# A change to a kernel

A Trainium2 kernel in raw Bass. Each change is traced through the code before it is run; then its result is given, and at the end why.

## The inputs

From the reference program:

~~~python
D_MODEL = 1024
BATCH = 1
SEQ = 256
DEPTH = 2
LRU_WIDTH = D_MODEL // 2
LRU_HEADS = 8
LRU_HEAD_DIM = LRU_WIDTH // LRU_HEADS
CONV_WIDTH = 4
LRU_C = 8.0
RWKV_WIDTH = D_MODEL // 2
RWKV_HEAD_DIM = 64
RWKV_HEADS = RWKV_WIDTH // RWKV_HEAD_DIM
DECAY_LORA = 64
AAA_LORA = 64
GATE_LORA = 128
RWKV_IN = 3 * RWKV_WIDTH + DECAY_LORA + AAA_LORA + GATE_LORA
EVEN_IN = 2 * LRU_WIDTH + RWKV_IN
GN_EPS = 64e-5
DIFF_HEAD_DIM = 64
DIFF_HEADS = D_MODEL // (2 * DIFF_HEAD_DIM)
DIFF_V_DIM = 2 * DIFF_HEAD_DIM
QKV_DIM = 2 * DIFF_HEADS * 2 * DIFF_HEAD_DIM + DIFF_HEADS * DIFF_V_DIM
ROPE_DIM = DIFF_HEAD_DIM // 4
ROPE_THETA = 500000.0
Q_BLOCK = 128
FFN_DIM = 2816
N_EXPERTS = 8
TOP_K = 2
EXPERT_DIM = 3584
RMS_EPS = 1e-6
F32 = jnp.float32
HEAD_DIM = 64
H_MLA = 8
H_MOBA = 8
MLA_WIDTH = H_MLA * HEAD_DIM
MOBA_WIDTH = H_MOBA * HEAD_DIM
D_MIX = MLA_WIDTH + MOBA_WIDTH
Q_LORA = 256
KV_LORA = 128
NOPE_DIM = 64
ROPE_DIM_2 = 32
V_DIM = HEAD_DIM
QK_DIM = NOPE_DIM + ROPE_DIM_2
def setup_inputs(seed=0):
    out = dict(first_inputs(seed))
    for name, value in second_inputs(seed + 1).items():
        if name != "x":
            out[name + "_2"] = value
    return out
def setup_inputs(seed=0):
    import zlib
    import numpy as np
    out = dict(_drawn_inputs(seed))
    spreads = {}
    factors = {'e_gate_a_b': 8.0,
     'e_gate_x_b': 8.0,
     'e_k_k': 5.003,
     'e_k_a': 2.867,
     'e_gn_w': 3.784,
     'e_gn_b': 3.861,
     'o_k_norm': 3.204,
     'o_lambda_q1': 2.719,
     'o_subln': 4.035,
     'norm_g_2': 8.0,
     'b_ada_2': 8.0,
     'mla_q_norm_g_2': 8.0,
     'mla_w_uq_2': 2.847,
     'mla_kv_norm_g_2': 8.0,
     'mla_q_g_2': 8.0,
     'mla_k_g_2': 8.0,
     'moba_q_g_2': 8.0,
     'moba_k_g_2': 8.0,
     'rel_bias_2': 4.944}
    for name, (base, spread) in spreads.items():
        noise = np.random.default_rng([zlib.crc32(name.encode()), seed]).standard_normal(out[name].shape)
        drawn = base * np.exp(spread * noise) if base else spread * noise
        out[name] = __import__('jax').numpy.asarray(drawn.astype(out[name].dtype))
    for name, factor in factors.items():
        out[name] = (out[name] * factor).astype(out[name].dtype)
    return out
~~~

## The kernel

This version passes the check below. Parts that the changes do not touch are left out, as marked.

~~~python
import math
from contextlib import ExitStack
import numpy as np
import concourse.bass as bass
from concourse import mybir
F32 = mybir.dt.float32
F32R = mybir.dt.float32r
I32 = mybir.dt.int32
U32 = mybir.dt.uint32
ALU = mybir.AluOpType
ACT = mybir.ActivationFunctionType
AX = mybir.AxisListType.X
P = 128
T = 256
TT = T // P
D = 1024
KD = D // P
BANK = 512
W = 512
NC4 = W // P
HALF = 64
# ... lines 22 to 27 left out
E_CHUNKS = [1024, 1024, 1024, 512]
# ... lines 29 to 50 left out
MASKED = -1e30
TWO_PI = 2.0 * math.pi
DEPTH2 = 2
def const_tables():
# ... lines 55 to 72 stand in the diff
    parts["count8"] = np.broadcast_to(np.arange(8)[None, :], (P, 8))
    f1 = 500000.0 ** (-np.arange(0, 16, 2, dtype=np.float32) / np.float32(16))
    f2 = 10000.0 ** (-np.arange(0, 16, dtype=np.float32) / np.float32(16))
    parts["freq1"] = np.broadcast_to(f1[None, :], (P, 8))
    parts["freq2"] = np.broadcast_to(f2[None, :], (P, 16))
    at, where = 0, {}
    for name, a in parts.items():
        where[name] = (at, a.shape[1])
        at += a.shape[1]
    table = np.concatenate([np.asarray(a, np.float32) for a in parts.values()], 1)
    return np.ascontiguousarray(table), where
BIAS_ROW = 384
def bucket_table():
    dist = np.arange(T)
    nf = np.maximum(dist, 1).astype(np.float32)
    large = 16 + (np.log(nf / np.float32(16)) / np.float32(math.log(4096 / 16))
                  * np.float32(16)).astype(np.int32)
    bucket = np.where(dist < 16, dist, np.minimum(large, 31))
    out = np.zeros((32, BIAS_ROW), np.float32)
# ... lines 92 to 96 left out
CONSTS, WHERE = const_tables()
NCONST = CONSTS.shape[1]
# ... lines 99 to 101 left out
        self.bank = []
        self.index = {}
    def add(self, name, who, bank=None):
        self.index[name] = len(self.by)
        self.bank.append(len(self.by) % 8 if bank is None else bank)
        self.by.append(who)
    def emptied_before(self, i):
        earlier = [j for j in range(i) if self.bank[j] == self.bank[i]]
# ... lines 110 to 116 left out
LEVELS = (2, 4, 8, 16, 32)
# ... lines 118 to 122 left out
def make_plan():
    plan = Plan()
    add = plan.add
# ... lines 126 to 133 left out
    for c in W_IN_ORDER:
# ... lines 135 to 142 left out
                add(("gate_g", u), "a")
            for u in range(2):
                add(("key_norm", u), "v")
# ... lines 146 to 156 stand in the diff
        add(("by_token", u), "a")
    for s in LEVELS:
        for g in range(4):
            add(("U", s, g), "a")
        for g in range(4):
            add(("dY", s, g), "v")
            if s < LEVELS[-1]:
                add(("dX", s, g), "v")
    add("bias", "a")
    for tt in range(TT):
        add(("ZV", tt), "a")
        add(("OV", tt), "a")
    for c in range(4):
        if c:
            add(("Z", c), "v")
        add(("SA", c), "v")
        if c < 3:
            add(("dS", c), "v")
        add(("O", c), "a")
    for u in range(2):
        add(("OT", u), "v")
    row("w_out", 0)
    norm("ffn", 0)
    row("w_out", 1)
    norm("ffn", 1)
    last = len(FFN_CHUNKS) - 1
# ... lines 183 to 303 left out
class Halves:
# ... lines 305 to 311 left out
        self.before = []
# ... lines 313 to 316 left out
    def place_next(self):
        pair = self.ring[self.turn % len(self.ring)]
# ... lines 319 to 323 left out
    def add(self, name, dims, src, fill, split=True):
        self.index[name] = len(self.rows)
        self.rows.append((name, dims, src, fill if not split else None))
        if split:
            self.place_next()
            self.split.append(name)
            if fill is None:
                self.firsts += 1
            self.used[name] = ("fill", fill) if fill is not None else ("half", self.firsts)
    def over_k(self, name, w, c0, n, fill):
        for j in range(2):
            src = w[j * W:(j + 1) * W, c0:c0 + n].rearrange("(k p) n -> p k n", p=P)
            self.add(name + (j,), [KD // 2, n], src, fill if j else None)
def make_halves(I):
# ... lines 338 to 346 left out
    for c in range(len(FFN_CHUNKS) + 1):
# ... lines 348 to 350 left out
        for n in range(2 if c else 0):
            at, pw = FFN_CHUNKS[c - 1]
            src = I["e_ffn_down"][0][at:at + pw, n * BANK:(n + 1) * BANK]
# ... lines 354 to 358 left out
    for j in range(2):
        for c in range(2):
            src = I["o_w_o"][0][j * W:(j + 1) * W, c * BANK:(c + 1) * BANK].rearrange("(k p) n -> p k n", p=P)
            halves.add(("w_o", c, j), [KD // 2, BANK], src, ("w_o", c, TT - 1) if j else None)
    for l in range(DEPTH2):
        halves.place(Z_PAIRS + BASE_PAIRS)
        for c in Z_ORDER:
            c0, n = (0, HEAD0) if c == 0 else (HEAD0 + (c - 1) * BANK, BANK)
# ... lines 367 to 373 left out
        for j in (1, 0):
            for c in range(2):
                src = I["w_out_2"][l][j * W:(j + 1) * W, c * BANK:(c + 1) * BANK].rearrange("(k p) n -> p k n", p=P)
# ... lines 377 to 386 left out
for _half, _rows in enumerate((PARAM_ROWS, PARAM_ROWS_2)):
# ... lines 388 to 407 left out
class Chain:
    def __init__(self, eng, own):
        self.eng, self.own, self.made = eng, own, {}
    def __call__(self, instruction, to=None):
        sem = self.own if to is None else to
# ... lines 413 to 418 stand in the diff
def build(nc, I, consts, buckets, out):
    halves = make_halves(I)
    scratch = nc.dram_tensor("bias_rows", (NE, P * BIAS_ROW), F32, kind="Internal").ap()
    ctx = ExitStack()
    with ctx:
        def sb(name, shape, dt=F32):
            return ctx.enter_context(nc.sbuf_tensor(name, shape, dt))
        def sem(name):
            return ctx.enter_context(nc.semaphore(name))
        X = sb("X", [P, TT, D])
        xn_base = -(-nc.sbuf_base // 32) * 32
        XN = sb("XN", [P, TT, D])
        xt_base = -(-nc.sbuf_base // 32) * 32
        XT = sb("XT", [P, KD, T])
        YT = sb("YT", [P, KD, T])
        CST = sb("CST", [P, NCONST])
        BIAS = sb("BIAS", [P, NE, T])
# ... lines 436 to 444 left out
        bank = ctx.enter_context(nc.psum_tensor("bank", [P, 8 * BANK], F32))
        banks = [bank[:, i * BANK:(i + 1) * BANK] for i in range(8)]
        def R(at, n):
            assert at + n <= 25930
            return BIG[:, 12288 + at:12288 + at + n]
        def cst(name):
            at, n = WHERE[name]
            return CST[:, at:at + n]
# ... lines 453 to 460 left out
        IDENT = cst("ident")
        filled = sem("bank_filled")
# ... lines 463 to 518 left out
        inverse_in = sem("inverse_operands_ready")
        state_ready = sem("state_ready")
# ... lines 521 to 564 left out
        def fill(pe, name):
            i = PLAN.index[name]
            before = PLAN.emptied_before(i)
            if before is not None:
                pe.wait_ge(emptied[before[0]], before[1])
            return banks[PLAN.bank[i]]
        def take(eng, name):
            eng.wait_ge(filled, PLAN.filled(name))
            return banks[PLAN.bank[PLAN.index[name]]]
        def wait_taken(eng, name):
            i = PLAN.index[name]
            who = PLAN.by[i]
            eng.wait_ge(emptied[who], sum(w == who for w in PLAN.by[:i + 1]))
        def raw(eng, name):
            i = halves.index[name]
            eng.wait_ge(raw_loaded[i % RAW], 16 * (i // RAW + 1))
            n = halves.rows[i][1][0] * halves.rows[i][1][1]
            return BIG[:, i % RAW * HALF_TILE:i % RAW * HALF_TILE + n]
        def wait_used(eng, name):
            how, what = halves.used[name]
            if how == "fill":
                eng.wait_ge(filled, PLAN.filled(what))
            else:
                eng.wait_ge(first_half_used, what)
# ... lines 589 to 593 left out
        def at_head(tt, h):
            return tt * 8 + h % 2 * 4 + h // 2
        def v3(ap, n):
            return ap.rearrange("p (a b) -> p a b", a=n)
        PS = v3(R(0, CT_RW * T), CT_RW)
        GG = v3(R(3584, 1024), 4)
        BON = v3(R(4608, 1024), 4)
        KB = v3(R(5632, 1024), 4)
        KT = v3(R(6656, 1024), 4)
        QR = R(7680, 2048).rearrange("p (c w t) -> p c w t", c=4, w=2)
        TMK = v3(R(9728, 1024), TT)
        TMT = v3(R(10752, 1024), TT)
        TMV = v3(R(11776, 1024), TT)
# ... lines 607 to 609 left out
        EPP = R(21024, 1040).rearrange("p (c k t) -> p c k t", c=4, t=HALF + 1)
        EP, EPX = EPP[:, :, :, 1:HALF + 1], EPP[:, :, :, 0:HALF]
# ... lines 612 to 615 left out
        TWX = R(23600, 256)
        SXG = R(23856, 256)
        GAW = v3(R(24112, 512), 4)
        GXW = v3(R(24624, 512), 4)
        LX = v3(YT[:, :, :].rearrange("p a b -> p (a b)")[:, 0:4 * (T + CONV - 1)], 4)
# ... lines 621 to 640 stand in the diff
        SIL = v3(R(18432, 1024), 2)
        HH = v3(R(19456, 1024), 2)
        E_SIL = v3(R(18432, 1024), 2)
        E_HH = v3(R(19456, 1024), 2)
# ... lines 645 to 647 left out
        def split_part(name, at, n, base=big_base):
# ... lines 649 to 653 left out
        E_HTH, E_HTL = (split_part(f"expert_hidden_{part}", 12288 + 20480 + 1024 * j, 1024)
                        .rearrange("p (h k s) -> p h k s", h=2, k=4) for j, part in enumerate(("high", "low")))
        YEH, YEL = (split_part(f"expert_result_{part}", 12288 + 22528 + 1024 * j, 1024)
                    .rearrange("p (n c) -> p n c", n=2) for j, part in enumerate(("high", "low")))
        E_PT = v3(split_part("expert_places_transposed", 12288 + 24832, 256), TT)
        WM = {at: split_part(f"weights_at_{at}", at, HALF_TILE) for at in sorted({a for pair in halves.pairs for a in pair})}
        HTH, HTL = ([split_part(f"hidden_{part}{i}", 12288 + 20480 + 2048 * i + 1024 * j, 1024)
                     .rearrange("p (m k s) -> p m k s", m=TT, k=4) for i in range(2)]
                    for j, part in enumerate(("high", "low")))
# ... lines 663 to 665 left out
        JUNK = YT[:, 4:6, :].rearrange("p a b -> p (a b)")
        PICK, PICKED = (JUNK[:, 24 * i:24 * i + 24].rearrange("p (j e) -> p j e", e=NE) for i in range(2))
        OVERFLOW = JUNK[:, 48:96].rearrange("p (j m e) -> p j m e", m=TT, e=NE)
        DIAG = v3(YT[:, 6, :], TT)
# ... lines 670 to 708 left out
        s_pl = small(16).rearrange("p (c k) -> p c k", c=4)
# ... lines 710 to 793 left out
        def e_take(eng, it, name):
            eng.wait_ge(m_filled, it * E_N + (E_N + E_PLAN.index[name] + 1))
            return banks[E_PLAN.index[name] % E_BANKS][:, :]
        def e_wait_taken(eng, it, name):
            i = E_PLAN.index[name]
            eng.wait_ge(m_emptied[E_PLAN.by[i]], e_count(it, E_PLAN.by[i], i))
        def e_tile_used(eng, it, q):
            kind, c, j = E_TILES[q]
            if kind == "Dn":
                eng.wait_ge(down_done, it * N_DOWN + E_DOWN.index((kind, c, j)) + 1)
            elif j == last_of(c):
                eng.wait_ge(m_filled, it * E_N + E_PLAN.index[(kind, c, halves_of(c) - 1)] + 1)
            else:
                eng.wait_ge(m_first, it * N_INNER + E_INNER.index((kind, c, j)) + 1)
        def e_load(sp, expert, q):
# ... lines 809 to 811 left out
            if kind == "Dn":
                src = down_d[:, bass.ds(expert, 1), at // P + 2 * j:at // P + 2 * j + 2, :]
            else:
                w = gate_d if kind == "G" else up_d
                src = w[:, bass.ds(expert, 1), k * j:k * j + k, at:at + E_CHUNKS[c]]
            dst = half(q % E_SLOTS).rearrange("p (l k n) -> p l k n", l=1, k=k)
            sp.dma_start(dst, src).then_inc(m_loaded[q % E_SLOTS], 16)
# ... lines 819 to 841 left out
        def e_tile(eng, it, name):
            q = E_TILES.index(name)
            eng.wait_ge(m_loaded[q % E_SLOTS], it * (16 * TURNS) + 16 * (q // E_SLOTS + 1))
            return half(q % E_SLOTS)
        def bc(a, axis, shape):
            return a.unsqueeze(axis).broadcast_to(shape)
        @block.sync
        def _(sp):
            sp.dma_start(X[:, :, :], I["x"][0].rearrange("(m p) d -> p m d", p=P)).then_inc(x_loaded, 16)
            sp.dma_start(CST[:, 0:P], consts[:, 0:P]).then_inc(ident_loaded, 16)
            for i, (name, dims, src, fill_after) in enumerate(halves.rows):
# ... lines 853 to 865 left out
                sp.dma_start(dst, src).then_inc(raw_loaded[i % RAW], 16)
                if i == RAW - 1:
                    sp.dma_start(CST[:, P:], consts[:, P:]).then_inc(const_loaded, 16)
# ... lines 869 to 872 left out
        def _(pool):
# ... lines 874 to 895 left out
            for dst, src in loads:
                pool.dma_start(dst, src, allow_slow_non_contiguous=True).then_inc(small_loaded, 16)
# ... lines 898 to 902 left out
            for dst, name in ((GAW, "e_gate_a_w"), (GXW, "e_gate_x_w")):
                src = I[name][0].rearrange("(c h) i j -> h i c j", h=2)
# ... lines 905 to 909 left out
            pool.dma_start(rows, ROWB[0:NE, :].unsqueeze(1).broadcast_to([NE, P, BIAS_ROW])).then_inc(bias_saved, 16)
# ... lines 911 to 915 left out
            def modulation_weights(first, end):
                for q in range(first, end):
# ... lines 918 to 920 left out
                    for h in range(2):
                        l, n0 = divmod(i * ADA_W + h * 1024, 3 * D)
                        src = I["w_ada_2"][l][k * P:(k + 1) * P, n0:n0 + 1024]
# ... lines 924 to 939 left out
        def _(pe):
            mm = nc.tensor.matmul
# ... lines 942 to 1037 left out
            def loras():
                pe.wait_ge(small_loaded, 16 * N_SMALL)
                pe.wait_ge(lora_in, 2)
                for u in range(4):
                    rows = slice(0, 64) if u < 2 else slice(64, 128)
                    src = TWX[0:64, :] if u < 2 else PS[64:128, 12, :]
# ... lines 1044 to 1075 left out
            def bonuses():
                pe.wait_ge(key_squares, 5)
                for u in range(2):
                    b = fill(pe, ("bonus", u))
                    for j in range(2):
                        last = mm(b[:, j * T:(j + 1) * T], cst("same_head"), TMP[:, 2 * u + j, :],
                                  start=True, stop=True)
                    last.then_inc(filled, 1)
            def rows_by_token(units):
                for u in units:
                    src = (KB, KT, PS[:, 8:12, :])[u // 2]
                    b = fill(pe, ("by_token", u))
                    for c in range(4):
                        last = nc.tensor.transpose(b[:, c * P:(c + 1) * P],
                                                   src[:, c, (u % 2) * P:(u % 2 + 1) * P], IDENT)
# ... lines 1091 to 1102 left out
            w_in(4, 0)
            key_norms()
            w_in(4, 1)
            w_in(1, 0)
# ... lines 1107 to 1139 stand in the diff
                    for name in ("dY", "dX"):
                        if name == "dX" and s == LEVELS[-1]:
                            continue
                        b = fill(pe, (name, s, gr))
# ... lines 1144 to 1151 stand in the diff
            for tt in range(TT):
# ... lines 1153 to 1187 stand in the diff
            def columns_after(j, tag, row):
                if j == 1:
                    wait_taken(pe, row)
# ... lines 1191 to 1196 left out
            def ffn_hidden(c):
                for m in range(TT):
                    b = fill(pe, ("hT", c, m))
                    wait_taken(pe, ("Up", c, m))
                    for k in range(FFN_CHUNKS[c][1] // P):
                        last = nc.tensor.transpose(b[:, k * P:(k + 1) * P], HH[:, m, k * P:(k + 1) * P], IDENT)
                    last.then_inc(filled, 1)
            def modulation(i):
                pe.wait_ge(ada_used, KD * (i + 1))
                b = fill(pe, ("mod", i))
                for j in range(ADA_W // P):
                    last = mm(b[:, j:j + 1], ADAS[i][:, j * P:(j + 1) * P], cst("ones")[:, 0:1], start=True, stop=True)
# ... lines 1209 to 1374 left out
            def scattered(it):
                for n in range(2):
                    for m in range(TT):
# ... lines 1378 to 1380 left out
                        mm(b, E_PT[:, m, :], YEL[:, n, :], start=False, stop=True).then_inc(m_filled, 1)
# ... lines 1382 to 1460 left out
            for l in range(DEPTH2):
# ... lines 1462 to 1499 left out
                def values(u):
                    g = u % 4
                    b = fill(pe, ("pair", l, "values", u))
                    wait_taken(pe, ("pair", l, "weightsT", u, 1))
# ... lines 1504 to 1578 left out
        def _(v):
# ... lines 1580 to 1583 left out
            MUL, ADD, SUB = ALU.mult, ALU.add, ALU.subtract
# ... lines 1585 to 1608 left out
            def x_out(tag, gain=None, shift=None, units=range(4)):
                for u in units:
# ... lines 1611 to 1617 left out
                    for k in range(2):
                        i = 2 * u + k
                        src = b[:, k * T:(k + 1) * T]
                        to = ev if k else None
# ... lines 1622 to 1762 left out
            def lru_decay():
                wait_taken(v, ("lru_gate", 3))
                v.wait_ge(filled, PLAN.filled(("dY", LEVELS[-1], 3)))
# ... lines 1766 to 1769 left out
            def lru_scan():
                v.wait_ge(root_ready, 1)
                V(tt_(T2, T2, GX, MUL))
                V(tt_(T2, T2, XC, MUL))
# ... lines 1774 to 1805 stand in the diff
            for c in range(4):
                r = slice(64 * (c % 2), 64 * (c % 2) + 64)
                if c:
                    b = take(v, ("Z", c))
                    wait_taken(v, ("ZV", c // 2))
# ... lines 1811 to 1821 stand in the diff
                    lru_reciprocal(0)
                elif c == 1:
                    lru_reciprocal(1)
                    V(stt(T2, T2, 2.0, T1, MUL, MUL), root_arg)
                elif c == 2:
                    lru_scan()
                elif c == 3:
                    lambda_difference()
                    low(2)
            wait_taken(v, ("O", 3))
            V(tt_(OO, OO, OVAL, ADD))
            heads = OO.rearrange("p m (h w) -> p (m h) w", w=64)
            sq = GSQ.rearrange("p m (h w) -> p (m h) w", w=64)
            V(d.reduce_sum(s_mean, heads, AX))
            V(ts(s_mean, s_mean, 1.0 / 64, None, MUL))
            V(tt_(heads, heads, bc(s_mean, 2, [P, 16, 64]), SUB))
            V(tt_(sq, heads, heads, MUL))
            V(d.reduce_sum(s_var, sq, AX))
            V(ts(s_var, s_var, 1.0 / 64, 64e-5, MUL, ADD), gn_var)
            def y_lows(c):
                x_lows[0] += 1
                v.wait_ge(x_high, x_lows[0])
                V(tt_(XTL[:, c:c + 4, :], YT[:, c:c + 4, :], XTH[:, c:c + 4, :].bitcast(F32), SUB), y_low)
# ... lines 1845 to 1847 left out
            V(tt_(heads, heads, bc(s_var, 2, [P, 16, 64]), MUL), gn_ready)
            for u in range(2):
                b = take(v, ("OT", u))
                for j in range(2):
                    c = 2 * u + j
                    V(ts(YT[:, 4 + c, :], b[:, j * T:(j + 1) * T], prm("e_gn_w", c), prm("e_gn_b", c), MUL, ADD),
                      ev if j else None)
            V(tt_(YT[:, 4:8, :], YT[:, 4:8, :], BON, ADD))
            V(tt_(YT[:, 4:8, :], YT[:, 4:8, :], GG, MUL), yT_ready)
# ... lines 1857 to 1973 left out
            def scaled(hf):
# ... lines 1975 to 1977 left out
                V(tt_(keys, keys, bc(roots, 3, [P, TT, 8, 64]), MUL))
# ... lines 1979 to 1982 left out
            future = cst("future")[:, P:].unsqueeze(1).unsqueeze(1).broadcast_to([P, 2, 2, P])
            def masked(u):
                take(v, ("diff", "scores", u, 1))
                at0 = 2 * (u % 2) * BANK
                x = bank[:, at0:at0 + 2 * BANK].rearrange("p (c k) -> p c k", c=2)[:, :, 0:3 * P]
# ... lines 1988 to 1996 left out
            def values_out(u):
                take(v, ("diff", "values", u, 1))
                o = bank[:, 6 * BANK:8 * BANK].rearrange("p (m x) -> p m x", m=TT)[:, :, 0:2 * (P + 1)]
                o = o.rearrange("p m (c w) -> p m c w", c=2)
                ratio = s_ratio[:, u % 2]
                V(d.reciprocal(ratio, o[:, :, 1, 0]))
                V(d.tensor_copy(s_sum0[:, :, u], o[:, :, 0, 0]))
# ... lines 2004 to 2011 stand in the diff
                s0 = s_sum0[:, :, 4 * hf:4 * hf + 4]
                V(stt(s_eps, s0, 1e-6, s0, MUL, MUL))
                V(stt(a, a, 1.0 / P, s_eps, MUL, ADD), o_sums)
            def o_norm(hf):
# ... lines 2016 to 2018 left out
                V(tt_(o, o, bc(a, 3, [P, TT, 4, P]), MUL), o_scaled)
# ... lines 2020 to 2090 left out
            def lows_of(it):
                split = [0]
                def low_through(q):
                    for q in range(split[0], min(q + 1, N_SPLIT)):
                        v.wait_ge(w_high, it * N_SPLIT + (q + 1))
                        tt_(E_WL[q % E_SLOTS], half(q % E_SLOTS), E_WH[q % E_SLOTS].bitcast(F32), SUB).then_inc(w_low, 1)
# ... lines 2097 to 2113 left out
            def selected(column):
                for m in range(TT):
                    ts(PSEL[:, m, :], cst("count128"), 1.0, column(m), ADD, ALU.is_equal).then_inc(m_places, 1)
# ... lines 2117 to 2147 left out
            def x_low(it, take_bank):
                for u in range(2):
# ... lines 2150 to 2152 left out
                    tt_(XGL[:, k4, :], b, XGH[:, k4, :].bitcast(F32), SUB).then_inc(me, 1)
            def result_low(it):
                for n in range(2):
                    v.wait_ge(ye_high, it * 2 + (n + 1))
                    tt_(YEL[:, n, :], banks[E_BANKS + n][:, :], YEH[:, n, :].bitcast(F32), SUB).then_inc(ye_low, 1)
# ... lines 2158 to 2166 left out
            def item(it, low_through, first=False):
                v.wait_ge(me, it * E_BY["v"] + E_BY["v"])
                def hidden_low(c):
                    for h in range(halves_of(c)):
                        b = e_take(v, it, ("hT", c, h)).rearrange("p (k s) -> p k s", k=4)
                        v.wait_ge(xh_high, it * N_HT + (2 * c + h + 1))
                        tt_(E_HTL[:, h], b, E_HTH[:, h].bitcast(F32), SUB).then_inc(me, 1)
# ... lines 2174 to 2207 left out
            for l in range(DEPTH2):
# ... lines 2209 to 2212 left out
                def z_out(c):
                    c0, n = (0, HEAD0) if c == 0 else (HEAD0 + (c - 1) * BANK, BANK)
# ... lines 2215 to 2368 left out
        def _(act):
            A = Chain(act, a_done)
            f = nc.scalar.activation
            ea = emptied["a"]
# ... lines 2373 to 2447 left out
            per_chunk = CW.rearrange("p c (k t) -> p c k t", t=HALF)
# ... lines 2449 to 2457 left out
            A(f(s_kn, take(act, "key_sum")[:, 0:16], ACT.Sqrt), ea)
            for u in range(2):
                b = take(act, ("gate_g", u)).rearrange("p (c t) -> p c t", c=2)
                A(f(GG[:, 2 * u:2 * u + 2, :], b, ACT.Copy), ea)
# ... lines 2462 to 2465 left out
            for u in (2, 3):
                b = take(act, ("w_in", u)).rearrange("p (c t) -> p c t", c=2)
                A(f(LG[:, 2 * u - 4:2 * u - 2, :], b, ACT.Gelu_apprx_tanh), ea)
# ... lines 2469 to 2473 left out
            A(f(s_ang, s_ang, ACT.Sin), sines)
            sigmoids("lru_gate", (GA, GX), ("e_gate_a_b", "e_gate_x_b"))
            for u in (4, 5, 0, 1, 2, 3):
# ... lines 2477 to 2483 stand in the diff
                A(f(ZVAL[:, tt, :], take(act, ("ZV", tt)), ACT.Copy), ea)
                A(f(OVAL[:, tt, :], take(act, ("OV", tt)), ACT.Copy), ea)
            act.wait_ge(decay_arg, 1)
            A(f(T2, T1, ACT.Tanh))
            A(f(GA, T1, ACT.Exp, scale=-1.0), decay_ready)
            for c in range(4):
                r = slice(64 * (c % 2), 64 * (c % 2) + 64)
                A(f(OO[r, c // 2, :], take(act, ("O", c))[r, :], ACT.Copy), ea)
                if c == 1:
                    root(1, root_arg, root_ready, T2)
            act.wait_ge(lru_done, 1)
            A(f(XTH[:, 0:4, :], YT[:, 0:4, :], ACT.Copy), x_high)
            root(1, gn_var, gn_root, s_var)
            act.wait_ge(yT_ready, 1)
            A(f(XTH[:, 4:8, :], YT[:, 4:8, :], ACT.Copy), x_high)
# ... lines 2499 to 2510 left out
            def hidden_high(c):
                kt = FFN_CHUNKS[c][1] // P
                for m in range(TT):
                    b = take(act, ("hT", c, m))[:, 0:kt * P].rearrange("p (k s) -> p k s", s=P)
                    A(f(HTH[c % 2][:, m, 0:kt, :], b, ACT.Copy), x_high)
            last_c = len(FFN_CHUNKS) - 1
            for c, (_, w) in enumerate(FFN_CHUNKS):
# ... lines 2518 to 2628 left out
            def highs_of(it):
                split = [0]
                def high_through(q):
                    for q in range(split[0], min(q + 1, N_SPLIT)):
                        act.wait_ge(m_loaded[q % E_SLOTS], it * (16 * TURNS) + 16 * (q // E_SLOTS + 1))
                        f(E_WH[q % E_SLOTS], half(q % E_SLOTS), ACT.Copy).then_inc(w_high, 1)
# ... lines 2635 to 2655 left out
            def x_high_part(take_bank):
                for u in range(2):
                    b = take_bank(u).rearrange("p (k s) -> p k s", k=4)
                    f(XGH[:, 4 * u:4 * u + 4, :], b, ACT.Copy).then_inc(xg_high, 1)
            def result_high(it):
                act.wait_ge(down_done, it * N_DOWN + N_DOWN)
                for n in range(2):
                    f(YEH[:, n, :], banks[E_BANKS + n][:, :], ACT.Copy).then_inc(ye_high, 1)
# ... lines 2664 to 2666 left out
            def item(it, high_through, first=False):
                def hidden_high(c):
                    for h in range(halves_of(c)):
                        b = e_take(act, it, ("hT", c, h)).rearrange("p (k s) -> p k s", k=4)
                        f(E_HTH[:, h], b, ACT.Copy).then_inc(xh_high, 1)
# ... lines 2672 to 2674 left out
                for c in range(EC):
# ... lines 2676 to 2684 left out
                    if c == 0:
                        high_through(e_at("G", 0) + 4)
                        b = e_take(act, it, "PT")[:, 0:T].rearrange("p (m t) -> p m t", m=TT)
                        f(E_PT, b, ACT.Copy).then_inc(me, 1)
# ... lines 2689 to 2706 left out
            for l in range(DEPTH2):
# ... lines 2708 to 2715 left out
                def z_out(c):
                    c0, n = (0, HEAD0) if c == 0 else (HEAD0 + (c - 1) * BANK, BANK)
# ... lines 2718 to 2726 left out
                def exponentials(u):
                    g = u % 4
                    act.wait_ge(maxima, UNITS * (l + 1) + u + 1)
                    if u >= 2:
                        act.wait_ge(filled, PLAN.filled(("pair", l, "weightsT", u - 2, 1)))
# ... lines 2732 to 2739 left out
                def weights_out(u):
                    for c in range(2):
                        b = take(act, ("pair", l, "weightsT", u, c))[:, 0:3 * P].rearrange("p (k q) -> p k q", k=3)
                        if u >= 2 and c == 0:
                            act.wait_ge(filled, PLAN.filled(("pair", l, "values", u - 2)))
# ... lines 2745 to 2796 left out
def packed(inputs):
# ... lines 2798 to 2800 left out
    twice = [np.asarray(inputs[n])[l] for l in range(DEPTH2) for n in ("moba_q_g_2", "moba_k_g_2")]
# ... lines 2802 to 2831 left out
~~~

## The check

Each version is built for the chip and then run in the instruction-level simulator with its race detector on. The run must end, and the outputs must be finite and agree with the reference within bounds. A version can fail by a data race, a semaphore race, a deadlock, NaN or inf, wrong values, a read of memory that it has not written, or a refusal by the build. The simulator fills memory that was never written with NaN and refuses most reads of bytes that still belong to an earlier tile.

## Change 1, to the kernel above

~~~diff
--- before.py
+++ after.py
@@ -55,18 +55,23 @@
     j = np.arange(P)[:, None]
     t = np.arange(P)[None, :]
     same = (j // HALF) == (t // HALF)
+    def in_chunk(a):
+        return np.concatenate([a[0:HALF, 0:HALF], a[HALF:, HALF:]], 0)
     parts = {
         "ident": (j == t),
         "same_head": same,
-        "before_same": same & (j < t),
-        "until_same": same & (j <= t),
-        "after_same": same & (j > t),
+        "before_chunk": in_chunk(j < t),
+        "until_chunk": in_chunk(j <= t),
+        "after_chunk": in_chunk(j > t),
+        "ident_chunk": in_chunk(j == t),
         "before": (j < t),
         "ones": np.ones((P, P)),
     }
     for s in (1, 2, 4, 8, 16, 32):
-        parts[f"join{s}"] = (j // (2 * s) == t // (2 * s)) & (j % (2 * s) >= s) & (t % (2 * s) < s)
-    parts["join1_up"] = parts["join1"].T
+        join = (j // (2 * s) == t // (2 * s)) & (j % (2 * s) >= s) & (t % (2 * s) < s)
+        parts[f"join{s}"] = in_chunk(join)
+        if s == 1:
+            parts["join1_up"] = in_chunk(join.T)
     parts["future"] = np.concatenate([np.zeros((P, P)), np.where(t > j, MASKED, 0.0)], 1)
     parts["restart"] = np.broadcast_to((np.arange(T) % HALF != 0)[None, :], (P, T))
     parts["count128"] = np.broadcast_to(t, (P, P))
@@ -146,11 +151,13 @@
         elif c == W_IN_ORDER[4]:
             for u in range(2):
                 add(("bonus", u), "v")
-    for u in range(8):
-        add(("AB", u), "v")
-        add(("CB", u), "v")
-    for u in range(4):
-        add(("A", u), "v")
+    for tt in range(TT):
+        for at, name in enumerate(("AB", "CB")):
+            for q in range(2):
+                add((name, tt, q), "v", 4 * tt + 2 * at + q)
+    for tt in range(TT):
+        for q in range(2):
+            add(("A", tt, q), "v", 2 * tt + q)
     for u in range(4):
         add(("lru_gate", u), "a")
     for u in (4, 5, 0, 1, 2, 3):
@@ -413,6 +420,10 @@
         self.made[sem.num] = self.made.get(sem.num, 0) + 1
         instruction.then_inc(sem, 1)
         self.eng.wait_ge(sem, self.made[sem.num])
+    def twice(self, instruction, sem):
+        self.made[sem.num] = self.made.get(sem.num, 0) + 2
+        instruction.then_inc(sem, 2)
+        self.eng.wait_ge(sem, self.made[sem.num])
     def once_more(self, sem):
         self.made[sem.num] += 1
         self.eng.sem_inc(sem, 1)
@@ -621,20 +632,20 @@
         XC, LG = BIAS[:, 0:4, :], BIAS[:, 4:8, :]
         GA, GX = XT[:, 0:4, :], XT[:, 4:8, :]
         T1, T2 = (v3(XN[:, i, :], 4) for i in range(2))
-        B1T = v3(R(12800, 2048), 16)
-        CB2 = v3(R(14848, 4096), 16)
-        AL = v3(R(18944, 2048), 16)
-        YI = v3(R(20992, 2048), 16)
-        XI = v3(YT[:, :, :].rearrange("p a b -> p (a b)"), 16)
-        AM = v3(R(0, 2048), 16)
-        UU = XN[:, :, :].rearrange("p a b -> p (a b)").rearrange("p (a b) -> p a b", a=16)
-        ST = [v3(R(2048, 512), 4), v3(R(5632, 512), 4)]
+        B1T = v3(R(12800, 1024), 16)
+        CB2 = v3(R(14848, 2048), 16)
+        AL = v3(R(18944, 1024), 16)
+        YI = v3(R(20992, 1024), 16)
+        XI = v3(YT[:, 0:4, :].rearrange("p a b -> p (a b)"), 16)
+        AM = v3(R(0, 1024), 16)
+        UU = v3(XN[:, 0, :], 16)
+        ST = [v3(R(2048, 256), 4), v3(R(5632, 256), 4)]
         ZS = R(2560, 512)
         ZVAL, OVAL = v3(R(0, 1024), TT), v3(R(1024, 1024), TT)
         SAN = R(3072, 512)
         OO = v3(R(6656, 1024), TT)
         GSQ = v3(R(9728, 1024), TT)
-        DS = v3(R(6144, 512), 4)
+        DS = v3(R(6144, 256), 4)
         ROWB = R(23040, BIAS_ROW)
         BUCK = R(25500, BIAS_ROW)
         ROWS = R(3968, 2 * P)
@@ -1107,33 +1118,33 @@
             bonuses()
             w_in(1, 1)
             pe.wait_ge(chunk_ops, 1)
-            for u in range(8):
-                tt, h = u // 4, u // 2 % 2
-                r = slice(64 * h, 64 * h + 64)
+            def head_blocks(name, tt, lhs, rhs, n):
+                b = [fill(pe, (name, tt, q)) for q in range(2)]
+                for c in range(4):
+                    for q in range(2):
+                        for k in range(2):
+                            r, t = slice(HALF * q, HALF * q + HALF), slice(tt * P + HALF * k, tt * P + HALF * k + HALF)
+                            last = mm(b[q][HALF * k:HALF * k + HALF, c * n:(c + 1) * n], lhs(r, c, t), rhs(r, c, t),
+                                      start=True, stop=True)
+                        if c == 3:
+                            last.then_inc(filled, 1)
+            for tt in range(TT):
                 for name, src in (("AB", KB), ("CB", KT)):
-                    b = fill(pe, (name, u))
-                    for j in range(2):
-                        c = 2 * (u % 2) + j
-                        last = mm(b[:, j * T:(j + 1) * T], src[r, c, tt * P:(tt + 1) * P],
-                                  QR[r, c, :, tt * P:(tt + 1) * P], start=True, stop=True)
-                    last.then_inc(filled, 1)
-            for u in range(4):
-                b = fill(pe, ("A", u))
-                for i in range(4):
-                    tt, c, r = u // 2, i, slice(64 * (u % 2), 64 * (u % 2) + 64)
-                    last = mm(b[:, i * P:(i + 1) * P], QR[r, c, 0, tt * P:(tt + 1) * P],
-                              KB[r, c, tt * P:(tt + 1) * P], start=True, stop=True)
-                last.then_inc(filled, 1)
+                    head_blocks(name, tt, lambda r, c, t: src[r, c, t], lambda r, c, t: QR[r, c, :, t], P)
+            for tt in range(TT):
+                head_blocks("A", tt, lambda r, c, t: QR[r, c, 0, t], lambda r, c, t: KB[r, c, t], HALF)
             lru_gates()
             pe.wait_ge(shifted, 4)
             rows_by_token((4, 5, 0, 1, 2, 3))
+            chunks = [slice(0, HALF), slice(HALF, P)]
             for n, s in enumerate(LEVELS):
                 for gr in range(4):
                     pe.wait_ge(inverse_in, 4 * n + gr + 1)
                     b = fill(pe, ("U", s, gr))
                     for i in range(4):
-                        last = mm(b[:, i * P:(i + 1) * P], AM[:, 4 * gr + i, :], YI[:, 4 * gr + i, :],
-                                  start=True, stop=True)
+                        for r in chunks:
+                            last = mm(b[r, i * HALF:(i + 1) * HALF], AM[r, 4 * gr + i, :], YI[r, 4 * gr + i, :],
+                                      start=True, stop=True)
                     last.then_inc(filled, 1)
                 for gr in range(4):
                     wait_taken(pe, ("U", s, gr))
@@ -1144,8 +1155,9 @@
                         for i in range(4):
                             k = 4 * gr + i
                             lhs, rhs = (XI, UU) if name == "dY" else (UU, XI)
-                            last = mm(b[:, i * P:(i + 1) * P], lhs[:, k, :], rhs[:, k, :],
-                                      start=True, stop=True)
+                            for r in chunks:
+                                last = mm(b[r, i * HALF:(i + 1) * HALF], lhs[r, k, :], rhs[r, k, :],
+                                          start=True, stop=True)
                         last.then_inc(filled, 1)
             b = fill(pe, "bias")
             mm(b[0:NE, 0:BIAS_ROW], s_relb[0:32, :], BUCK[0:32, :], start=True, stop=True).then_inc(filled, 1)
@@ -1153,35 +1165,43 @@
                 for name, w in (("ZV", 0), ("OV", 1)):
                     b = fill(pe, (name, tt))
                     for h in range(8):
-                        last = mm(b[:, h * 64:(h + 1) * 64], CB2[:, at_head(tt, h), w * P:(w + 1) * P],
-                                  TMV[:, tt, h * 64:(h + 1) * 64], start=True, stop=True)
+                        for r in chunks:
+                            last = mm(b[r, h * 64:(h + 1) * 64], CB2[r, at_head(tt, h), w * HALF:(w + 1) * HALF],
+                                      TMV[r, tt, h * 64:(h + 1) * 64], start=True, stop=True)
                     last.then_inc(filled, 1)
             wait_taken(pe, ("dY", LEVELS[-1], 3))
             for c in range(4):
-                tt, r = c // 2, slice(64 * (c % 2), 64 * (c % 2) + 64)
-                t0 = slice(tt * P, (tt + 1) * P)
-                def group(name, parts):
-                    b = fill(pe, name)
-                    for i, (c0, n, lhs, rhs) in enumerate(parts):
-                        last = mm(b[:, c0:c0 + n], lhs, rhs, start=i == 0, stop=i == len(parts) - 1,
-                                  skip_group_check=True)
-                    last.then_inc(filled, 1)
-                state = lambda w: [(p * P, P, QR[:, p, w, t0], ST[c % 2][:, p, :]) for p in range(4)] if c else []
+                tt, r = c // 2, chunks[c % 2]
+                t0 = slice(c * HALF, (c + 1) * HALF)
+                heads = [(h // 2, chunks[h % 2], slice(h * HALF, (h + 1) * HALF)) for h in range(8)]
+                def from_state(b, w, start, stop):
+                    for h, (p, ch, at) in enumerate(heads):
+                        last = mm(b[r, at], QR[ch, p, w, t0], ST[c % 2][ch, p, :], start=start and h == 0,
+                                  stop=stop and h == 7, skip_group_check=True)
+                    return last
+                def from_chunk(b, lhs, rhs, start):
+                    for h, (p, ch, at) in enumerate(heads):
+                        last = mm(b[r, at], lhs[r, at_head(tt, h), :], rhs[r, at], start=start and h == 0,
+                                  stop=h == 7, skip_group_check=True)
+                    return last
+                out = fill(pe, ("O", c))
                 if c:
                     pe.wait_ge(state_ready, c)
-                    group(("Z", c), state(0))
+                    from_state(fill(pe, ("Z", c)), 0, True, True).then_inc(filled, 1)
+                    from_state(out, 1, True, False)
                     wait_taken(pe, ("Z", c))
                 else:
                     wait_taken(pe, ("ZV", 0))
-                z = ZS if c else ZVAL[:, 0, :]
-                group(("SA", c), [(h * 64, 64, YI[r, at_head(tt, h), :], z[r, h * 64:h * 64 + 64])
-                                  for h in range(8)])
+                from_chunk(fill(pe, ("SA", c)), YI, ZS if c else ZVAL[:, 0, :], True).then_inc(filled, 1)
                 wait_taken(pe, ("SA", c))
                 if c < 3:
-                    group(("dS", c), [(p * P, P, a[r, tt, p * P:(p + 1) * P], b_[r, p * P:(p + 1) * P])
-                                      for p in range(4) for a, b_ in ((TMK, SAN), (TMT, TMV[:, tt, :]))])
-                group(("O", c), state(1)
-                      + [(h * 64, 64, B1T[r, at_head(tt, h), :], SAN[r, h * 64:h * 64 + 64]) for h in range(8)])
+                    b = fill(pe, ("dS", c))
+                    for p, ch, at in heads:
+                        to = b[ch, p * HALF:(p + 1) * HALF]
+                        mm(to, TMK[r, tt, at], SAN[r, at], start=True, stop=False, skip_group_check=True)
+                        last = mm(to, TMT[r, tt, at], TMV[r, tt, at], start=False, stop=True, skip_group_check=True)
+                    last.then_inc(filled, 1)
+                from_chunk(out, B1T, SAN, c == 0).then_inc(filled, 1)
             pe.wait_ge(gn_ready, 1)
             to_channels(("OT",), 2, lambda u: [(P, (2 * j + m) * P, OO[:, m, (2 * u + j) * P:(2 * u + j + 1) * P])
                                                for j in range(2) for m in range(TT)])
@@ -1774,32 +1794,39 @@
                 for c in range(4):
                     V(d.tensor_tensor_scan(T1[:, c, :], GA[:, c, :], T2[:, c, :], 0.0, MUL, ADD))
                 V(tt_(YT[:, 0:4, :], T1, LG, MUL), lru_done)
-            pair = CST[:, WHERE["before_same"][0]:WHERE["before_same"][0] + T]
-            for u in range(8):
-                i = 2 * u
-                b = take(v, ("AB", u)).rearrange("p (h w t) -> p h w t", h=2, w=2)
-                V(tt_(YI[:, i:i + 2, :], b[:, :, 0, :], bc(cst("join1_up"), 1, [P, 2, P]), MUL))
-                V(tt_(B1T[:, i:i + 2, :], b[:, :, 1, :], bc(cst("until_same"), 1, [P, 2, P]), MUL), ev)
-                b = take(v, ("CB", u)).rearrange("p (h t) -> p h t", h=2)
-                V(tt_(CB2[:, i:i + 2, :], b, bc(pair, 1, [P, 2, T]), MUL), ev)
+            pair = CST[:, WHERE["before_chunk"][0]:WHERE["before_chunk"][0] + P]
+            def blocks_of(tt):
+                return slice(8 * tt, 8 * tt + 8)
+            for tt in range(TT):
+                take(v, ("AB", tt, 1))
+                x = bank[:, 4 * tt * BANK:(4 * tt + 2) * BANK].rearrange("p (i w t) -> p i w t", w=2, t=HALF)
+                V(tt_(YI[:, blocks_of(tt), :], x[:, :, 0, :], bc(cst("join1_up"), 1, [P, 8, HALF]), MUL))
+                V.twice(tt_(B1T[:, blocks_of(tt), :], x[:, :, 1, :], bc(cst("until_chunk"), 1, [P, 8, HALF]), MUL), ev)
+                take(v, ("CB", tt, 1))
+                x = bank[:, (4 * tt + 2) * BANK:(4 * tt + 4) * BANK].rearrange("p (i x) -> p i x", x=P)
+                V.twice(tt_(CB2[:, blocks_of(tt), :], x, bc(pair, 1, [P, 8, P]), MUL), ev)
             def join(s, gr):
                 q = slice(4 * gr, 4 * gr + 4)
-                V(tt_(AM[:, q, :], AL[:, q, :], bc(cst(f"join{s}"), 1, [P, 4, P]), MUL), inverse_in)
-            for u in range(4):
-                q = slice(4 * u, 4 * u + 4)
-                b = take(v, ("A", u)).rearrange("p (h t) -> p h t", h=4)
-                V(tt_(AL[:, q, :], b, bc(cst("after_same"), 1, [P, 4, P]), MUL), ev)
-                V(tt_(XI[:, q, :], AL[:, q, :], bc(cst("join1"), 1, [P, 4, P]), MUL))
-                V(tt_(XI[:, q, :], bc(IDENT, 1, [P, 4, P]), XI[:, q, :], SUB))
-                V(tt_(YI[:, q, :], bc(IDENT, 1, [P, 4, P]), YI[:, q, :], SUB))
-                join(LEVELS[0], u)
+                V(tt_(AM[:, q, :], AL[:, q, :], bc(cst(f"join{s}"), 1, [P, 4, HALF]), MUL), inverse_in)
+            for tt in range(TT):
+                q = blocks_of(tt)
+                take(v, ("A", tt, 1))
+                x = bank[:, 2 * tt * BANK:(2 * tt + 2) * BANK].rearrange("p (q x) -> p q x", q=2)[:, :, 0:4 * HALF]
+                after = cst("after_chunk").unsqueeze(1).unsqueeze(1).broadcast_to([P, 2, 4, HALF])
+                V.twice(tt_(AL[:, q, :].rearrange("p (q c) t -> p q c t", q=2),
+                            x.rearrange("p q (c t) -> p q c t", c=4), after, MUL), ev)
+                V(tt_(XI[:, q, :], AL[:, q, :], bc(cst("join1"), 1, [P, 8, HALF]), MUL))
+                V(tt_(XI[:, q, :], bc(cst("ident_chunk"), 1, [P, 8, HALF]), XI[:, q, :], SUB))
+                V(tt_(YI[:, q, :], bc(cst("ident_chunk"), 1, [P, 8, HALF]), YI[:, q, :], SUB))
+                join(LEVELS[0], 2 * tt)
+                join(LEVELS[0], 2 * tt + 1)
             for n, s in enumerate(LEVELS):
                 for gr in range(4):
                     q = slice(4 * gr, 4 * gr + 4)
-                    b = take(v, ("dY", s, gr)).rearrange("p (h t) -> p h t", h=4)
+                    b = v3(take(v, ("dY", s, gr))[:, 0:4 * HALF], 4)
                     V(tt_(YI[:, q, :], YI[:, q, :], b, SUB), ev)
                     if s < LEVELS[-1]:
-                        b = take(v, ("dX", s, gr)).rearrange("p (h t) -> p h t", h=4)
+                        b = v3(take(v, ("dX", s, gr))[:, 0:4 * HALF], 4)
                         V(tt_(XI[:, q, :], XI[:, q, :], b, SUB), ev)
                         join(LEVELS[n + 1], gr)
             lru_decay()
@@ -1811,11 +1838,12 @@
                     V(tt_(ZS[r, :], b[r, :], ZVAL[r, c // 2, :], ADD), ev)
                 V(ts(SAN[r, :], take(v, ("SA", c))[r, :], -1.0, None, MUL), ev)
                 if c < 3:
-                    b = take(v, ("dS", c)).rearrange("p (h t) -> p h t", h=4)
-                    V(tt_(DS, b, bc(cst("same_head"), 1, [P, 4, P]), MUL), ev)
+                    b = v3(take(v, ("dS", c))[:, 0:4 * HALF], 4)
                     if c:
-                        V(tt_(DS, DS, ST[c % 2], ADD))
-                    V(tt_(ST[(c + 1) % 2], DS, bc(s_pl[:, :, c], 2, [P, 4, P]), MUL), state_ready)
+                        V(tt_(DS, b, ST[c % 2], ADD), ev)
+                    else:
+                        V(d.tensor_copy(DS, b), ev)
+                    V(tt_(ST[(c + 1) % 2], DS, bc(s_pl[:, :, c], 2, [P, 4, HALF]), MUL), state_ready)
                 if c == 0:
                     v.wait_ge(decay_ready, 1)
                     V(ts(T1, T2, 1.0, None, ADD))
@@ -2004,8 +2032,7 @@
                 V(stt(ratio, s_sum0[:, :, u], s_lam[:, 2:3], ratio, MUL, MUL))
                 out_u = OA[:, :, u * P:(u + 1) * P]
                 V(tt_(out_u, o[:, :, 1, 1:], bc(ratio, 2, [P, TT, P]), MUL))
-                V(tt_(out_u, o[:, :, 0, 1:], out_u, ADD), ev)
-                V.once_more(ev)
+                V.twice(tt_(out_u, o[:, :, 0, 1:], out_u, ADD), ev)
             def o_sums_of(hf):
                 v.wait_ge(o_squares, 4 * hf + 4)
                 a = v3(s_mean, TT)[:, :, 4 * hf:4 * hf + 4]
@@ -2477,7 +2504,7 @@
                 token_rows(u)
             for s in LEVELS:
                 for gr in range(4):
-                    b = take(act, ("U", s, gr)).rearrange("p (h t) -> p h t", h=4)
+                    b = v3(take(act, ("U", s, gr))[:, 0:4 * HALF], 4)
                     A(f(UU[:, 4 * gr:4 * gr + 4, :], b, ACT.Copy), ea)
             A(f(ROWB[0:NE, :], take(act, "bias")[0:NE, 0:BIAS_ROW], ACT.Copy), ea)
             for tt in range(TT):
~~~

### Trace

1. The hunks, in order.
- Constants: the same-chunk masks shrink to [128, 64] through `in_chunk`; `ident_chunk` is new.
- Plan: AB/CB become (name, tt, q) on bank 4tt+2at+q, A on bank 2tt+q. The entry count stays 16 + 4.
- `Chain.twice`: one instruction increments by 2, then waits.
- SBUF views B1T, CB2, AL, YI, XI, AM, UU, ST, DS are halved, with the same start offsets.
- PE: `head_blocks`; U, dY/dX and ZV/OV are split by `chunks`; `from_state` and `from_chunk`; `out` is filled at the loop top; dS is per head.
- Vector: two-bank reads with `V.twice(..., ev)`, narrower dY/dX/dS reads, DS by copy or add.
- `values_out`: `twice` replaces `once_more`.
- Scalar: the U read is narrowed to 256 columns.

2. Semaphore counts. PE increments `filled` at c == 3, once per q, in the plan's order: AB q0, q1, CB q0, q1 per tt, then A. Vector adds 2 per pair, so `ev` rises by 20 as before. A wait for the q0 entry's odd count is met only by the jump of 2 from one instruction that reads both banks, so one increment alone satisfies it. `take(v, ("AB", tt, 1))` covers q0, because the Trainium skill (TensorE: Matmul & The Clock Gate) states that matmuls complete in program order. The counts agree.

3. Bank reuse. AB0 uses banks 0,1; CB0 2,3; AB1 4,5; CB1 6,7; A0 0,1; A1 2,3. `emptied_before` searches by `self.bank`, so A0 waits for AB0's read, which needs only earlier fills. Later entries without an explicit bank use index % 8, with unchanged indices. No cycle arises here.

4. Row tiles in `head_blocks`. Operands start at partition 64q and write `b[q]`, so each row tile has its own bank. Within a bank, k selects output partitions 0-63 or 64-127. The rhs `QR[r, c, :, t]` is [64, 2, 64], which gives 128 columns and n = P. Each matmul has start and stop, and nothing accumulates. Vector's block index i = 4q + c matches `at_head` (h%2*4 + h//2). `pair` spans `before_chunk` and `until_chunk`, 128 columns. This closes.

5. U, dY/dX, ZV/OV. Each matmul reads operands at rows r and writes `b[r, ...]`. The two row tiles share a bank but write partitions 0-63 and 64-127, which are different quadrants. The Trainium skill (PSUM — Partial Sum Buffer) reports the measured collision for two row tiles writing one bank × quadrant, and cites AWS that different row tiles may not access one bank at once. These pairs are clean under the quadrant rule and suspect under the stricter one. All columns that are read (0:256, or 0:512 for ZV/OV) are written on all 128 partitions.

6. `out = fill(pe, ("O", c))` at the loop top: deadlock? Let ZV0 have index j. Then OV0 = j+1, ZV1 = j+2, OV1 = j+3, SA0 = j+4, dS0 = j+5, O0 = j+6, Z1 = j+7, SA1 = j+8, dS1 = j+9, O1 = j+10, Z2 = j+11, O2 = j+14, Z3 = j+15, SA3 = j+16, O3 = j+17.
- O0 waits on j−2, a dY of the last level, already waited on by `wait_taken`.
- O1 waits on ZV1, taken by Scalar earlier.
- O2 waits on O0, filled in trip 0.
- O3 waits on dS1.
All of these fills precede the wait. O's bank differs from the Z, SA and dS banks of the same trip (trip 1: j+2 against j+7, j, j+1 modulo 8; trip 3: j+1 against j+7, j). `filled` still rises in the order Z, SA, dS, O. No deadlock.

7. `from_state`, trip c = 1. Here r = 64:128. The matmuls are `mm(b[r, at], QR[ch, p, w, t0], ST[c % 2][ch, p, :])` with ch = `chunks[h % 2]`.
- h = 0: operands at partitions 0-63, output partitions 64-127, columns 0-63.
- h = 1: operands at partitions 64-127, output partitions 64-127, columns 64-127, same bank.
These are row tiles 0 and 64 writing the same bank and the same quadrants, back to back. No `then_inc` or wait stands between them; only `last` increments. The PSUM page named in step 5 gives exactly this case as a collision and says that software must synchronise it. Program order of start and completion does not stop the two from overlapping in time. The old `state` matmuls used all 128 partitions, so one row tile only. The conflict occurs in the Z bank and again in the O bank, for c = 1, 2, 3, on every schedule.

8. dS and `from_chunk`. Operands sit at rows r throughout a trip, so they form one row tile. The dS outputs alternate `ch`, which are column tiles. Bits for dS: each head's start clears the bank's bits on its quadrants, writes, and the second matmul adds before the next start. Earlier results keep their data. Trip 0's SA starts at h = 0, and later heads find clear bits and overwrite. In O for c ≥ 1, `from_state` starts at h = 0 and sets all 512 columns on r, and `from_chunk` adds. The start of other groups falls on other banks (step 6). The values are consistent.

9. State layout. dS `b[ch, p*64:...]` is key channels by value channels of head 2p + h%2, so ST[ch, p, :] matches what `from_state` reads, and the `same_head` mask is no longer needed. For c = 0, `state_ready` is not awaited and ST is not read. ST[(c+1)%2] is written by Vector after `take(("dS", c))`, which follows the PE's reads of that buffer in trip c−1. In `V(tt_(DS, b, ST, ADD), ev)` there is one PSUM input, which is legal.

10. SBUF overlaps. The views shrink within their old ranges: AM 0-1024 lies under ZVAL as before, and UU is now T1's bytes only. `lru_decay` waits for the last dY fill before it uses T1. XI lies inside its old YT range. No new overlap appears. Some of the lines that use constants between the hunks are left out.

11. `values_out`: the +2 on the last reader replaces +1 followed by a sequencer +1, with the same total. The Trainium skill gives compute increments as 1, and does not say that 2 is refused.

12. Weighing. Counts, bank cycles, accumulation bits and layouts close. The certain fault is step 7: alternating row tiles write one bank × quadrant without ordering, first in ("Z", 1). Under the stricter reading, the U matmuls of step 5 would conflict even earlier, with the same kind of failure. `head_blocks` separates its row tiles by bank, and `from_state` does not. The forecast is a PSUM bank conflict.

Verdict before the run: it fails with a data race (chance of passing: 27 in 100).

### Result

The version failed with a data race.

~~~text
PsumBankConflict: PSUM bank conflict (core 0): PE WRITE(bank) and the earlier PE WRITE(bank) both use PSUM bank 1, partitions 64-95, and nothing orders them: the earlier instruction is PE instruction #1252 and engine PE is only synchronized with PE instructions through #1243. PSUM collision: two Tensor Engine matmuls from different row tiles (stationary operands at SBUF partitions 0 and 64, tiling mode 64x64) write the same PSUM bank quadrant (partitions 64-127 and 64-127) without ordering. The PE array runs different row tiles of one tiling mode concurrently; on trn2 this is NRT error 1004 (PSUM_COLLISION) at 4 or more fp32 columns per matmul and silently wrong sums at 1-2 columns.
Prior Instruction I-2277 :  PE Matmult wait:S[bank_emptied_by_scalar]>=42 out=[dt.float32@bank_set+262656:[[4096, 64], [1, 64]]] in=[dt.float32@BIG_set+17920:[[38218, 64], [1, 64]], dt.float32@BIG_set+20032:[[38218, 64], [1, 64]]] start_tensor_calc=True stop_tensor_calc=False tile_size=(64, 64) tile_position=(0, 64) 
Current Instruction I-2278 :  PE Matmult out=[dt.float32@bank_set+262720:[[4096, 64], [1, 64]]] in=[dt.float32@BIG_set+2463872:[[38218, 64], [1, 64]], dt.float32@BIG_set+2465984:[[38218, 64], [1, 64]]] start_tensor_calc=False stop_tensor_calc=False tile_size=(64, 64) tile_position=(64, 64) 
~~~

## Trying a fix

Step 7 found this: I-2277 and I-2278 are heads 0 and 1 of `("Z", 1)`, row tiles 0 and 64, both writing bank 1, partitions 64-127. A repair must order each tile switch, in O too; waiting inside `from_state` serves both banks.

~~~diff
--- before.py
+++ after.py
@@ -530,4 +530,5 @@
         inverse_in = sem("inverse_operands_ready")
         state_ready = sem("state_ready")
+        state_half_done = sem("state_half_done")
         gn_ready = sem("group_norm_ready")
         gn_var = sem("group_variance_ready")
@@ -1176,7 +1177,10 @@
                 heads = [(h // 2, chunks[h % 2], slice(h * HALF, (h + 1) * HALF)) for h in range(8)]
                 def from_state(b, w, start, stop):
-                    for h, (p, ch, at) in enumerate(heads):
-                        last = mm(b[r, at], QR[ch, p, w, t0], ST[c % 2][ch, p, :], start=start and h == 0,
-                                  stop=stop and h == 7, skip_group_check=True)
+                    for i, (p, ch, at) in enumerate(heads[0::2] + heads[1::2]):
+                        if i == 4:
+                            last.then_inc(state_half_done, 1)
+                            pe.wait_ge(state_half_done, 2 * c - 1 + w)
+                        last = mm(b[r, at], QR[ch, p, w, t0], ST[c % 2][ch, p, :], start=start and i == 0,
+                                  stop=stop and i == 7, skip_group_check=True)
                     return last
                 def from_chunk(b, lhs, rhs, start):
~~~

Even heads share row tile 0 and complete before the odd heads on row tile 64 begin. The counts are 1 to 6 over trips 1 to 3. The first matmul still clears the bits, and the columns stay disjoint. Before `from_chunk` adds into O, the wait for SA covers the earlier O matmuls. The new risks are one more semaphore and a later fault that this one hid; both look smaller than the closed fault. Chance of passing: 85 in 100.

The patched version passed the check.

The run confirms the cure for Z and O in all three trips, though the patched version was not run on a chip. It gives up the overlap of even with odd heads within each bank. "must order each tile switch" is too strong: a bank per row tile, as in `head_blocks`, would also cure, and the patch leaves the switch from Z's odd heads to O's even heads unordered, rightly, across two banks.

## Why change 1 failed

The rule is in the Trainium skill (PSUM — Partial Sum Buffer): two matmuls from different row tiles of one tiling mode must not write one bank × quadrant unordered. Before the change the `state` matmuls took `QR[:, p, w, t0]`, all 128 partitions, so a single row tile protected these lines. On a chip the skill reports error 1004 from 4 fp32 columns per matmul, and these write 64.

The trace in hindsight. Step 7 decided it, and step 12 named ("Z", 1), the reported pair.

False: step 1, "stays 16 + 4": it becomes 8 + 4 = 12 entries. Step 2, "rises by 20 as before": `ev` rises by 12, matching the new plan. Step 3, "unchanged indices": later indices drop by 8, so their banks stay.

Settled for the checker only: step 5's U, dY/dX and ZV/OV pairs ran unflagged and remain in the patched version; these runs did not try the stricter per-bank AWS wording on a chip. The build accepted step 11's increment of 2. Step 10's claim on `lru_decay` using T1 rested on left-out lines.

To carry over. When matmuls are split into smaller row tiles, list for each pair that no wait orders, adjacent or not, the operands' start partition and the output's bank and partitions. Different row tiles of one tiling mode writing the same bank and quadrant need separate banks, a wait on completion or an explicit drain between them, or, by the quadrant rule that this checker applies, separate quadrants.
